# Per-chunk triangular-inverse schedule of the RWKV mixer: the second head group's first merge level interleaved with the first group's later levels on PE, ACT and DVE

A Trainium2 kernel in raw Bass, reviewed for correctness before it was run.

## The reference

~~~python
import jax
import jax.numpy as jnp
from jax import lax
import numpy as np
D_MODEL = 1024
BATCH = 1
SEQ = 1024
DEPTH = 2
DEC_BATCH = 8
DEC_SEQ = 4
PAST_LEN = 2048
PAGE_SIZE = 128
N_MIXERS = 2
N_MLA_LAYERS = (DEPTH + 1) // 2
N_RWKV_LAYERS = DEPTH // 2
N_META = 16
D_FF = 4 * D_MODEL
RMS_EPS = 1e-6
NEG_INF = -1e30
MLA_HEADS = 8
QK_NOPE = 128
QK_ROPE = 64
V_HEAD = 128
Q_LORA = 3 * D_MODEL // 8
KV_LORA = D_MODEL // 4
ROPE_THETA = 10000.0
ATTN_SCALE = (QK_NOPE + QK_ROPE) ** -0.5
Q_BLOCK = 128
RWKV_HEAD = 64
RWKV_HEADS = D_MODEL // RWKV_HEAD
DECAY_LORA = 64
AAA_LORA = 64
GATE_LORA = 128
GN_EPS = 64e-5
kernel_name = 'mla_rwkv7_hybrid_step'
def rmsnorm(x, g):
    xf = x.astype(jnp.float32)
    y = xf * lax.rsqrt(jnp.mean(xf * xf, axis=-1, keepdims=True) + RMS_EPS)
    return (y * g.astype(jnp.float32)).astype(x.dtype)
def rope(x, pos):
    half = x.shape[-1] // 2
    inv_freq = ROPE_THETA ** (-jnp.arange(half, dtype=jnp.float32) / half)
    ang = pos.astype(jnp.float32)[:, None] * inv_freq[None, :]
    cos = jnp.cos(ang)[:, None, :]
    sin = jnp.sin(ang)[:, None, :]
    xf = x.astype(jnp.float32)
    x1, x2 = xf[..., :half], xf[..., half:]
    return jnp.concatenate([x1 * cos - x2 * sin, x2 * cos + x1 * sin], axis=-1).astype(x.dtype)
def mla_project(h, pos, w_qkv_a, q_a_norm, kv_a_norm, w_q_b, w_kv_b):
    B, T, _ = h.shape
    a = h @ w_qkv_a
    c_q = rmsnorm(a[..., :Q_LORA], q_a_norm)
    c_kv = rmsnorm(a[..., Q_LORA:Q_LORA + KV_LORA], kv_a_norm)
    k_pe = rope(a[..., Q_LORA + KV_LORA:][:, :, None, :], pos)[:, :, 0]
    q = (c_q @ w_q_b).reshape(B, T, MLA_HEADS, QK_NOPE + QK_ROPE)
    q_pe = rope(q[..., QK_NOPE:], pos)
    w_uk = w_kv_b.reshape(KV_LORA, MLA_HEADS, QK_NOPE + V_HEAD)[..., :QK_NOPE]
    q_lat = jnp.einsum('bthn,chn->bthc', q[..., :QK_NOPE], w_uk)
    return q_lat, q_pe, c_kv, k_pe
def mla_output(o_lat, w_kv_b, w_o):
    B, T = o_lat.shape[:2]
    w_uv = w_kv_b.reshape(KV_LORA, MLA_HEADS, QK_NOPE + V_HEAD)[..., QK_NOPE:]
    o = jnp.einsum('bthc,chv->bthv', o_lat, w_uv).reshape(B, T, MLA_HEADS * V_HEAD)
    return o @ w_o
def mla_prompt_attend(q_lat, q_pe, c_kv, k_pe):
    B, T = q_lat.shape[:2]
    n_blk = -(-T // Q_BLOCK)
    pad = n_blk * Q_BLOCK - T
    def blocks(t):
        t = jnp.pad(t, ((0, 0), (0, pad), (0, 0), (0, 0)))
        return jnp.moveaxis(t.reshape((B, n_blk, Q_BLOCK) + t.shape[2:]), 1, 0)
    key_pos = jnp.arange(T)
    def one_block(args):
        ql, qp, start = args
        s = jnp.einsum('bqhc,bsc->bhqs', ql, c_kv) + jnp.einsum('bqhr,bsr->bhqs', qp, k_pe)
        q_pos = start + jnp.arange(Q_BLOCK)
        s = jnp.where(key_pos[None, :] <= q_pos[:, None], s.astype(jnp.float32) * ATTN_SCALE, NEG_INF)
        p = jax.nn.softmax(s, axis=-1).astype(c_kv.dtype)
        return jnp.einsum('bhqs,bsc->bqhc', p, c_kv)
    o = lax.map(one_block, (blocks(q_lat), blocks(q_pe), jnp.arange(n_blk) * Q_BLOCK))
    o = jnp.moveaxis(o, 0, 1).reshape(B, n_blk * Q_BLOCK, MLA_HEADS, KV_LORA)
    return o[:, :T]
def mla_sample_attend(q_lat, q_pe, c_new, kpe_new, c_past, kpe_past):
    S = q_lat.shape[1]
    P = c_past.shape[1]
    s_past = jnp.einsum('bqhc,bpc->bhqp', q_lat, c_past) + jnp.einsum('bqhr,bpr->bhqp', q_pe, kpe_past)
    s_new = jnp.einsum('bqhc,bsc->bhqs', q_lat, c_new) + jnp.einsum('bqhr,bsr->bhqs', q_pe, kpe_new)
    causal = jnp.arange(S)[None, :] <= jnp.arange(S)[:, None]
    s_new = jnp.where(causal, s_new.astype(jnp.float32) * ATTN_SCALE, NEG_INF)
    s = jnp.concatenate([s_past.astype(jnp.float32) * ATTN_SCALE, s_new], axis=-1)
    p = jax.nn.softmax(s, axis=-1).astype(c_new.dtype)
    return (jnp.einsum('bhqp,bpc->bqhc', p[..., :P], c_past)
            + jnp.einsum('bhqs,bsc->bqhc', p[..., P:], c_new))
def _wkv_step(S, inp):
    r, w, k, v, a, b = inp
    sa = jnp.einsum('bhvk,bhk->bhv', S, a)
    S = S * w[:, :, None, :] + sa[..., None] * b[:, :, None, :] + v[..., None] * k[:, :, None, :]
    return S, jnp.einsum('bhvk,bhk->bhv', S, r)
def rwkv7_time_mix(h, shift_prev, wkv0, mu, w_r, w_k, w_v, w_o, dw0, dw1, dw2,
                   aw0, aw1, aw2, gw1, gw2, k_k, k_a, r_k, ln_w, ln_b):
    B, T, D = h.shape
    H, N = RWKV_HEADS, RWKV_HEAD
    x_prev = jnp.concatenate([shift_prev.astype(h.dtype)[:, None], h[:, :-1]], axis=1)
    xx = x_prev - h
    xr, xw, xk, xv, xa, xg = (h + xx * mu[j] for j in range(6))
    r = xr @ w_r
    k = xk @ w_k
    v = xv @ w_v
    log_w = -jax.nn.softplus(-(dw0 + jnp.tanh(xw @ dw1) @ dw2)) - 0.5
    a = jax.nn.sigmoid(aw0 + (xa @ aw1) @ aw2)
    g = jax.nn.sigmoid(xg @ gw1) @ gw2
    def heads(t):
        return t.astype(jnp.float32).reshape(B, T, H, N)
    kk = heads(k * k_k)
    kk = kk / jnp.maximum(jnp.sqrt(jnp.sum(kk * kk, axis=-1, keepdims=True)), 1e-12)
    k = heads(k * (1.0 + (a - 1.0) * k_a))
    r, v, a = heads(r), heads(v), heads(a)
    decay = jnp.exp(-jnp.exp(heads(log_w)))
    def tm(t):
        return jnp.moveaxis(t, 1, 0)
    S_T, y = lax.scan(_wkv_step, wkv0.astype(jnp.float32),
                      (tm(r), tm(decay), tm(k), tm(v), tm(-kk), tm(kk * a)))
    y = jnp.moveaxis(y, 0, 1)
    mean = jnp.mean(y, axis=-1, keepdims=True)
    var = jnp.mean(jnp.square(y - mean), axis=-1, keepdims=True)
    y = ((y - mean) * lax.rsqrt(var + GN_EPS)).reshape(B, T, D) * ln_w.astype(jnp.float32) + ln_b.astype(jnp.float32)
    y = y + (jnp.sum(r * k * r_k.astype(jnp.float32), axis=-1, keepdims=True) * v).reshape(B, T, D)
    out = (y.astype(h.dtype) * g) @ w_o
    return out, h[:, -1], S_T
def sq_relu_mlp(x, w_up, w_down):
    u = jax.nn.relu(x @ w_up)
    return (u * u) @ w_down
def setup_inputs(seed: int = 0) -> dict:
    key = jax.random.key(seed)
    ks = iter(jax.random.split(key, 48))
    f32 = jnp.float32
    def nrm(shape, scale=1.0):
        return jax.random.normal(next(ks), shape, f32) * scale
    def uni(shape, lo, hi):
        return jax.random.uniform(next(ks), shape, f32, lo, hi)
    n_pages = PAST_LEN // PAGE_SIZE
    pool_pages = (DEC_BATCH * n_pages * 5) // 4
    page_table = jax.random.permutation(next(ks), pool_pages)[:DEC_BATCH * n_pages]
    page_table = page_table.reshape(DEC_BATCH, n_pages).astype(jnp.int32)
    NA, NR, D = N_MLA_LAYERS, N_RWKV_LAYERS, D_MODEL
    H, N = RWKV_HEADS, RWKV_HEAD
    return dict(
        x_prompt=nrm((BATCH, SEQ, D)),
        x_sample=nrm((DEC_BATCH, DEC_SEQ, D)),
        cache_kv_latent=nrm((NA, pool_pages, PAGE_SIZE, KV_LORA)),
        cache_k_rope=nrm((NA, pool_pages, PAGE_SIZE, QK_ROPE)),
        state_wkv=nrm((NR, DEC_BATCH, H, N, N), 0.3),
        state_shift=nrm((NR, DEC_BATCH, D)),
        page_table=page_table,
        meta_tokens=nrm((N_META, D)),
        norm_mix=1.0 + nrm((DEPTH, D), 0.1),
        norm_ffn=1.0 + nrm((DEPTH, D), 0.1),
        norm_final=1.0 + nrm((D,), 0.1),
        mla_w_qkv_a=nrm((NA, D, Q_LORA + KV_LORA + QK_ROPE), D ** -0.5),
        mla_q_a_norm=1.0 + nrm((NA, Q_LORA), 0.1),
        mla_kv_a_norm=1.0 + nrm((NA, KV_LORA), 0.1),
        mla_w_q_b=nrm((NA, Q_LORA, MLA_HEADS * (QK_NOPE + QK_ROPE)), Q_LORA ** -0.5),
        mla_w_kv_b=nrm((NA, KV_LORA, MLA_HEADS * (QK_NOPE + V_HEAD)), KV_LORA ** -0.5),
        mla_w_o=nrm((NA, MLA_HEADS * V_HEAD, D), (MLA_HEADS * V_HEAD) ** -0.5),
        rwkv_mu=uni((NR, 6, D), 0.0, 1.0),
        rwkv_w_r=nrm((NR, D, D), D ** -0.5),
        rwkv_w_k=nrm((NR, D, D), D ** -0.5),
        rwkv_w_v=nrm((NR, D, D), D ** -0.5),
        rwkv_w_o=nrm((NR, D, D), D ** -0.5),
        rwkv_decay_w0=uni((NR, D), -6.0, 1.0),
        rwkv_decay_w1=nrm((NR, D, DECAY_LORA), D ** -0.5),
        rwkv_decay_w2=nrm((NR, DECAY_LORA, D), 0.5 * DECAY_LORA ** -0.5),
        rwkv_a_w0=nrm((NR, D), 0.5),
        rwkv_a_w1=nrm((NR, D, AAA_LORA), D ** -0.5),
        rwkv_a_w2=nrm((NR, AAA_LORA, D), 0.5 * AAA_LORA ** -0.5),
        rwkv_g_w1=nrm((NR, D, GATE_LORA), D ** -0.5),
        rwkv_g_w2=nrm((NR, GATE_LORA, D), GATE_LORA ** -0.5),
        rwkv_k_k=0.85 + nrm((NR, D), 0.1),
        rwkv_k_a=1.0 + nrm((NR, D), 0.1),
        rwkv_r_k=nrm((NR, H, N), 0.1),
        rwkv_ln_w=1.0 + nrm((NR, D), 0.1),
        rwkv_ln_b=nrm((NR, D), 0.02),
        ffn_w_up=nrm((DEPTH, D, D_FF), D ** -0.5),
        ffn_w_down=nrm((DEPTH, D_FF, D), D_FF ** -0.5),
    )
def reference(x_prompt, x_sample, cache_kv_latent, cache_k_rope, state_wkv, state_shift, page_table,
              meta_tokens, norm_mix, norm_ffn, norm_final,
              mla_w_qkv_a, mla_q_a_norm, mla_kv_a_norm, mla_w_q_b, mla_w_kv_b, mla_w_o,
              rwkv_mu, rwkv_w_r, rwkv_w_k, rwkv_w_v, rwkv_w_o,
              rwkv_decay_w0, rwkv_decay_w1, rwkv_decay_w2,
              rwkv_a_w0, rwkv_a_w1, rwkv_a_w2, rwkv_g_w1, rwkv_g_w2,
              rwkv_k_k, rwkv_k_a, rwkv_r_k, rwkv_ln_w, rwkv_ln_b,
              ffn_w_up, ffn_w_down):
    f32 = jnp.float32
    B = x_prompt.shape[0]
    DB = x_sample.shape[0]
    meta = jnp.broadcast_to(meta_tokens.astype(x_prompt.dtype)[None], (B, N_META, D_MODEL))
    hp = jnp.concatenate([meta, x_prompt], axis=1)
    hs = x_sample
    pos_p = jnp.arange(hp.shape[1])
    pos_s = PAST_LEN + jnp.arange(hs.shape[1])
    kv_lat_p, k_rope_p, kv_lat_s, k_rope_s = [], [], [], []
    wkv_p, shift_p, wkv_s, shift_s = [], [], [], []
    for i in range(DEPTH):
        n_p = rmsnorm(hp, norm_mix[i])
        n_s = rmsnorm(hs, norm_mix[i])
        l = i // N_MIXERS
        if i % N_MIXERS == 0:
            proj = (mla_w_qkv_a[l], mla_q_a_norm[l], mla_kv_a_norm[l], mla_w_q_b[l], mla_w_kv_b[l])
            ql, qp, c_p, kp_p = mla_project(n_p, pos_p, *proj)
            y_p = mla_output(mla_prompt_attend(ql, qp, c_p, kp_p), mla_w_kv_b[l], mla_w_o[l])
            ql, qp, c_s, kp_s = mla_project(n_s, pos_s, *proj)
            c_past = cache_kv_latent[l, page_table].reshape(DB, -1, KV_LORA)
            kp_past = cache_k_rope[l, page_table].reshape(DB, -1, QK_ROPE)
            y_s = mla_output(mla_sample_attend(ql, qp, c_s, kp_s, c_past, kp_past), mla_w_kv_b[l], mla_w_o[l])
            kv_lat_p.append(c_p)
            k_rope_p.append(kp_p)
            kv_lat_s.append(c_s)
            k_rope_s.append(kp_s)
        else:
            rw = (rwkv_mu[l], rwkv_w_r[l], rwkv_w_k[l], rwkv_w_v[l], rwkv_w_o[l],
                  rwkv_decay_w0[l], rwkv_decay_w1[l], rwkv_decay_w2[l],
                  rwkv_a_w0[l], rwkv_a_w1[l], rwkv_a_w2[l], rwkv_g_w1[l], rwkv_g_w2[l],
                  rwkv_k_k[l], rwkv_k_a[l], rwkv_r_k[l], rwkv_ln_w[l], rwkv_ln_b[l])
            zero_shift = jnp.zeros((B, D_MODEL), f32)
            zero_state = jnp.zeros((B, RWKV_HEADS, RWKV_HEAD, RWKV_HEAD), f32)
            y_p, sh_p, st_p = rwkv7_time_mix(n_p, zero_shift, zero_state, *rw)
            y_s, sh_s, st_s = rwkv7_time_mix(n_s, state_shift[l], state_wkv[l], *rw)
            wkv_p.append(st_p)
            shift_p.append(sh_p)
            wkv_s.append(st_s)
            shift_s.append(sh_s)
        hp = hp + y_p
        hs = hs + y_s
        hp = hp + sq_relu_mlp(rmsnorm(hp, norm_ffn[i]), ffn_w_up[i], ffn_w_down[i])
        hs = hs + sq_relu_mlp(rmsnorm(hs, norm_ffn[i]), ffn_w_up[i], ffn_w_down[i])
    y_prompt = rmsnorm(hp, norm_final)[:, N_META:]
    y_sample = rmsnorm(hs, norm_final)
    return (y_prompt, y_sample,
            jnp.stack(kv_lat_p), jnp.stack(k_rope_p), jnp.stack(kv_lat_s), jnp.stack(k_rope_s),
            jnp.stack(wkv_p), jnp.stack(shift_p), jnp.stack(wkv_s), jnp.stack(shift_s))
_drawn_inputs = setup_inputs
def setup_inputs(seed=0):
    import zlib
    import numpy as np
    out = dict(_drawn_inputs(seed))
    spreads = {}
    factors = {'mla_q_a_norm': 3.885, 'rwkv_ln_b': 8.0}
    for name, (base, spread) in spreads.items():
        noise = np.random.default_rng([zlib.crc32(name.encode()), seed]).standard_normal(out[name].shape)
        drawn = base * np.exp(spread * noise) if base else spread * noise
        out[name] = jnp.asarray(drawn.astype(out[name].dtype))
    for name, factor in factors.items():
        out[name] = (out[name] * factor).astype(out[name].dtype)
    return out
~~~

## The kernel before

This version passed the check below.

Parts that the change does not touch are left out, as marked.

~~~python
from contextlib import ExitStack
import concourse.bass as bass
from concourse import mybir
F32 = mybir.dt.float32
F32R = mybir.dt.float32r
I32 = mybir.dt.int32
ALU = mybir.AluOpType
ACT = mybir.ActivationFunctionType
AX = mybir.AxisListType.X
P = 128
D = 1024
KT = D // P
NMETA, SEQ = 16, 1024
NP = NMETA + SEQ
DB, DS = 8, 4
ND = DB * DS
T = NP + ND
PIECES = [(0, 384), (384, 384), (768, T - 768)]
NT = 9
TAIL = T - 8 * P
EPS = 1e-6
NEG = -1e30
H, NOPE, ROPE, VH = 8, 128, 64, 128
QL, KVL = 384, 256
SCALE = float((NOPE + ROPE) ** -0.5)
QT = 104
NQ = NP // QT
PAST, PAGE = 2048, 128
NPG = PAST // PAGE
POOL = DB * NPG * 5 // 4
FF = 4096
FG = 256
NG = FF // FG
RH, RN = 16, 64
W_SCALE = float(2.718281828459045 ** -0.5)
GN_EPS = 64e-5
CH = 128
LOW, LEVELS = 4, 7
Q_ORDER = [9, 8, 0, 1, 7, 6, 2, 3, 5, 4]
PARTS = [[(j, min(4, q + 1 - j)) for j in range(0, q + 1, 4)] if q != 3 else [(0, 2), (2, 2)] for q in range(NQ)]
ATT_A = sum(-(-(q + 1) // 4) for q in range(NQ))
ATT_V = sum(len(p) for p in PARTS) + NQ // 2 - 1
HEADS_A, HEADS_V = 2 * (6 + ATT_A), 6 + 2 * (6 + ATT_V)
ROWS_AT = (0, 2, 3)
DVE_HEADS = 44
GATES = [(0, 512), (512, 256), (768, 256)]
TH, TS = T // 2, T // 4
NDG = FF // 512
SEVEN = (("A11", "11"), ("S2", "T2"), ("S3", "T3"), ("S1", "T1"), ("A12", "21"), ("A22", "T4"), ("S4", "22"))
X_1, Y_6, Z_7, W_5, X_2, Z_4, W_3 = range(7)
CHAIN = (0, 1, 2, 3, 0, 2, 3)
STEADY = [(i, s) for i in range(7) for s in range(2)]
FIRST = [(i, s) for s in range(2) for i in range(7)]
TO_ACT, TO_DVE = (X_1, X_2), (Y_6, Z_7, W_5, Z_4, W_3)
U_STEADY = [(q, s) for q in ("22", "11", "21", "12") for s in range(2)]
U_FIRST = [(q, s) for s in range(2) for q in ("22", "11", "21", "12")]
QUARTERS = ((0, 0), (0, 1), (1, 0), (1, 1))
BOTH = [(i, e) for i in range(7) for e in range(2)]
SUMS = {"T3": "22", "T1": "12", "T2": "11", "T4": "21"}
BLOCK = {"11": 0, "T2": 1, "T3": 2, "T1": 3, "21": 4, "T4": 5, "22": 6, "12": 7}
NDS = FF // 512 - 1
BLK, WPC, UPC, DPC, TPC = 4 * TH, 512, TS, 1024, 2 * TS
FEED_AT = [
# ... lines 64 to 83 left out
HEADS_AT = {"q_hi": 31328, "q_lo": 31328 + T, "k_hi": 31328 + 2 * T, "k_lo": 31328 + 3 * T, "k2_hi": 37696, "k2_lo": 37696 + T}
# ... lines 85 to 89 left out
NROW = R_SHIFT + DB
# ... lines 91 to 96 left out
TABLE, NTABLE = columns(("ident", P), ("ones", P), ("halves", P), ("rot", P), ("causal", QT), ("new_keys", DB * ND), ("same_row", P), ("group", 4), ("pair_block", 2))
MIXTAB, NMIXTAB = columns(("restart", 8 * P), ("head_cols", 34), ("head_rows", D), ("below", P), ("upto", P), ("tail_below", TAIL), ("tail_upto", TAIL), ("siblings_16", 64), ("tail_restart", TAIL), ("odd_block", 2))
NEARLY = MIXTAB["below"][0]
# ... lines 100 to 151 left out
def program(nc, A, O):
    ctx = ExitStack()
    with ctx:
        def sb(name, shape, dt=F32):
            return ctx.enter_context(nc.sbuf_tensor(name, shape, dt))
        def sem(name):
            return ctx.enter_context(nc.semaphore(name))
        bank = ctx.enter_context(nc.psum_tensor("bank", [P, 8, 512], F32))
        banks = [bank[:, i, :] for i in range(8)]
        pairs = [bank[:, first:first + 2, :] for first in (0, 4, 6, 2)]
        BA, BV = banks[0:4], banks[4:8]
        with nc.sbuf_tensor("x_hi", [P, KT, T], F32R) as x_hi:
# ... lines 164 to 169 left out
        BASE = 41700
        ARENA = BASE + NMIXTAB - NEARLY
        with ExitStack() as place:
            def piece(name, shape, dt=F32R):
                return place.enter_context(nc.sbuf_tensor(name, shape, dt))
            pass
        def exact(name, first, *dims):
            assert first % 8 == 0
            with ExitStack() as place:
                place.enter_context(nc.sbuf_tensor(f"ahead_of_{name}", [P, max(first, 8)], F32R)) if first else None
                return place.enter_context(nc.sbuf_tensor(name, [P, *dims], F32R))
# ... lines 181 to 198 left out
        FRONT_LO = KT * T
        token_hi = [exact(f"token_hi{p}", KT * at, KT, w) for p, (at, w) in enumerate(PIECES)]
        token_lo = [exact(f"token_lo{p}", FRONT_LO + KT * at, KT, w) for p, (at, w) in enumerate(PIECES)]
        WA_AT = 28080
        OUT_R = 7
# ... lines 204 to 351 left out
        DX = g(KT, T)
# ... lines 353 to 363 left out
        AR = [zx(8, 2, P)]
# ... lines 365 to 396 left out
        XE, DD = q(512), q(512)
# ... lines 398 to 400 left out
        Y = [q(D), q(D)]
# ... lines 402 to 408 left out
        MA = [ma_0, hx[:, 2048:4096]]
        RR, NR = hx[:, 4096:5120], hx[:, 5120:7168]
# ... lines 411 to 414 left out
        FT = pinv.rearrange("p k t -> p (k t)")[:, 0:2 * 8 * TAIL].rearrange("p (k a t) -> p k a t", k=8, a=2)
# ... lines 416 to 434 left out
        STATE_ORDER = (6, 7, 0, 1, 2, 3, 4, 5)
# ... lines 436 to 451 left out
        TILES = [(0, 1, 2), (3, 4, 5), (6, 7, 8)]
# ... lines 453 to 464 left out
        FRONT_W, FRONT_X, FRONT_SQ, FRONT_STD = 2 * KT, 3, NT, 3
        OUT_W, OUT_X = FRONT_W + OUT_R, FRONT_X + 3
# ... lines 467 to 478 left out
        def u_stored(eng, layer, q, g):
            us_b[layer][q].wait(eng, g, 32 if isinstance(g, int) and g == NG - 2 else None)
        halves_n = 2 * NDS
        prod_b = by_layer(sem("block_products"), 14, 14 * (NG + 4 * NDS))
# ... lines 483 to 499 left out
        pages = ctx.enter_context(nc.sbuf_tensor("pages", [1, DB * NPG], I32))
# ... lines 501 to 525 left out
        r_d = nc.dram_tensor("r_scratch", (NT, P, 8, P), F32).ap()
        k_d = nc.dram_tensor("k_scratch", (NT, P, 8, P), F32).ap()
        v_d = nc.dram_tensor("v_scratch", (NT, P, D), F32).ap()
        z_d = nc.dram_tensor("z_scratch", (P, KT, 8 * P), F32).ap()
        past_d = nc.dram_tensor("past_scratch", (DB * NPG, P, KVL + ROPE), F32).ap()
        h_d = nc.dram_tensor("hidden_scratch", (P, KT * T), F32).ap()
        u_d = nc.dram_tensor("u_scratch", (NG, 8, P, TH), F32).ap()
        MIXED = ("r", "gate", "k", "v")
# ... lines 534 to 544 left out
        def _(pe):
# ... lines 546 to 743 left out
            mark["projected"] = {}
            def project(hh, p, when):
                at, w = PIECES[p]
                product(rv, lambda j: wq[:, j, hh * 192:hh * 192 + NOPE], lambda j: cq[:, j, at:at + w], 3, w=w)
# ... lines 748 to 966 left out
            added(0, out_product_0)
            def up_group(layer, nth_group, order, before):
                f, g = space[layer], nth_group
                for i, s in order:
# ... lines 971 to 973 left out
                    if i == X_1 and before:
                        to_act_b[layer].wait(pe, g - 1, nth(before, TO_ACT, X_2, s))
                    if i == Y_6 and before:
                        to_dve_b[layer].wait(pe, g - 1, nth(before, TO_DVE, Y_6, s))
                    if i == Z_7 and before:
                        to_dve_b[layer].wait(pe, g - 1, nth(before, TO_DVE, Z_4, s))
                    if i == W_5 and before:
                        to_dve_b[layer].wait(pe, g - 1, nth(before, TO_DVE, W_3, s))
                    if i == X_2:
                        to_act_b[layer].wait(pe, g, nth(order, TO_ACT, X_1, s))
# ... lines 984 to 1101 left out
            mark["blocks"] = []
            def rates(c, w, half):
                lc_b.wait(pe, c)
                pair = [ra.bank(ahead=1), ra.bank(free=True)][::-1]
# ... lines 1106 to 1112 left out
            def sums_by_head(bank, w):
# ... lines 1114 to 1117 left out
                return ins
            def key_sums(c, w):
                sq_b.wait(pe, c)
                rv.done(sums_by_head(rv.bank(), w))
            def key_scales(c, w):
                inv_b.wait(pe, c)
                pair = [rv.bank(ahead=1), rv.bank(free=True)][::-1]
# ... lines 1125 to 1146 left out
            def big(m, token_major, between=None):
                for blk in range(4):
                    hi, lo = w_hi[blk % 2], w_lo[blk % 2]
                    pe.wait_ge(wlo_s, OUT_W + 4 * m + blk + 1)
                    for p, (at, w) in enumerate(PIECES):
                        if between is not None:
                            between(blk, p)
                        if blk == 0:
# ... lines 1155 to 1186 left out
            def first_chunk(blk, p):
                if (blk, p) == (1, 0):
                    pe.wait_ge(mixe_s, mixe_n)
                    rates(0, P, 0)
                    rates(0, P, 1)
                if (blk, p) == (2, 0):
                    key_sums(0, P)
                if (blk, p) == (2, 2):
                    key_scales(0, P)
                if (blk, p) == (3, 0):
                    before_keys(0, AR[0])
            big(2, True, first_chunk)
            meet(pe, here)
            mark["chunks_a"], mark["chunks_v"] = ra.filled.n, rv.filled.n
            def turn_b_k(c, w):
                bk_b.wait(pe, c)
                for src in (Bt, Kt):
# ... lines 1204 to 1211 left out
            def turn_bonus(w, summed_at):
                apart(a_drained, ra.filled.value(ra.filled.n - summed_at))
                b = ra.bank(free=ra.filled.n - summed_at <= 3)
                ra.done(turn(b[0:w, 0:P], bonus_rows[:, 0:w], P))
            def keep_busy(ring):
                b = ring.bank()
                mm(b[:, 0:2 * P], ident, table[:, 0:2 * P], True, True)
            def gates(c, w):
                gc_b.wait(pe, c)
                for at, n in GATES:
                    b = rv.bank()
                    rv.done(mm(b[0:w, 0:n], gc[:, 0:w], w_gate[:, at:at + n], True, True))
            def turn_z(c, w, out):
                z_b.wait(pe, c)
                for half in range(2):
# ... lines 1227 to 1243 left out
                b_b.wait(pe, 8)
                tail_halves(Bt, range(4 * d, 4 * d + 4), lambda rows, ct: ar[rows, ct, 0:1, 0:TAIL], 1)
            def b_with_r(d, ar):
                on_halves(Bt, range(4 * d, 4 * d + 4), lambda rows, ct: ar[rows, ct, 1, :], P)
            def k_with_both(d, n, ar):
                on_halves(Kt, range(4 * d + 2 * n, 4 * d + 2 * n + 2),
                          lambda rows, ct: ar[rows, ct, :, :].rearrange("p a w -> p (a w)"), 2 * P)
            def narrow(ring, drained):
                apart(ring.drained, ring.filled.value(min(ring.filled.n - drained, 3)))
                return ring.bank(free=True)
            def diagonal(h):
                return [(slice(z * 64, (z + 1) * 64), slice(h * P + z * 64, h * P + (z + 1) * 64)) for z in range(2)]
            def level_16(c, d, ma, filler):
                apart(x4_b.sem, c * x4_b.per + d + 1)
                b = narrow(rv, rv.filled.n - 3)
                for j in range(8):
                    for rows, cols in diagonal(8 * d + j):
                        ins = mm(b[rows, j * 64:(j + 1) * 64], ma[rows, cols], X4[rows, j * 64:(j + 1) * 64], True, True)
                rv.done(ins)
                w4_at = rv.filled.n
                filler()
                if d == 1:
                    keep_busy(rv)
                b = narrow(rv, w4_at)
                for j in range(8):
                    h = 8 * d + j
                    for rows, _ in diagonal(h):
                        ins = mm(b[rows, j * 32:(j + 1) * 32], W4[rows, j * 64:(j + 1) * 64], XD[rows, h * 32:(h + 1) * 32], True, True)
                rv.done(ins)
            def level_32(c, d, ma, filler):
                apart(x5_b.sem, c * x5_b.per + d + 1)
                b = narrow(ra, ra.filled.n - 3)
                for j in range(8):
                    for rows, cols in diagonal(8 * d + j):
                        ins = mm(b[rows, j * 64:(j + 1) * 64], ma[rows, cols], X5[rows, j * 64:(j + 1) * 64], True, True)
                ra.done(ins)
                w5_at = ra.filled.n
                filler()
                xt_b.wait(pe, c, d + 1)
                keep_busy(ra)
                b = narrow(ra, w5_at)
                for j in range(8):
                    for rows, cols in diagonal(j):
                        ins = mm(b[rows, j * 64:(j + 1) * 64], W5[rows, j * 64:(j + 1) * 64], XT[rows, cols], True, True)
                ra.done(ins)
            def level_64(d, ma, fillers):
                crossed_at = ra.filled.n
                fillers[2]()
                keep_busy(ra)
                b = narrow(ra, crossed_at)
                for j in range(8):
                    ins = turn(b[0:64, j * 64:(j + 1) * 64], XT[0:64, j * P:j * P + 64], 64)
                ra.done(ins)
                turned_at = ra.filled.n
                fillers[0]()
                keep_busy(ra)
                b = narrow(ra, turned_at)
                for j in range(8):
                    h = 8 * d + j
                    ins = mm(b[64:P, j * 64:(j + 1) * 64], ma[0:64, h * P + 64:(h + 1) * P], XW6[0:64, j * 64:(j + 1) * 64], True, True)
                ra.done(ins)
                w6_at = ra.filled.n
                fillers[1]()
                b = narrow(ra, w6_at)
                for j in range(8):
                    ins = mm(b[0:64, j * 64:(j + 1) * 64], XW6[64:P, j * 64:(j + 1) * 64], XT[64:P, j * P + 64:(j + 1) * P], True, True)
                ra.done(ins)
            def chunk(c, par, nth, finish=True, prepare=True, wn=P):
                ar, v, ma = AR[par], vt[par], MA[par]
                def first_sums(d):
                    s_b.wait(pe, c)
                    b = ra.bank()
                    for k in range(4):
                        mm(b[:, k * P:(k + 1) * P], ar[:, 4 * d + k, 0, :], Sm[:, 4 * d + k, :], k == 0, False, True)
                    for j in range(8):
                        h = 8 * d + j
                        ins = mm(b[:, j * RN:(j + 1) * RN], NR[:, j * 2 * P:j * 2 * P + P],
                                 v[:, h * RN:(h + 1) * RN], False, j == 7, True)
                    ra.done(ins)
                def finals(d, taken, stated):
                    keep_busy(ra)
                    ra.wait_drained()
                    b = ra.bank()
                    for j in range(8):
                        ins = mm(b[:, j * RN:(j + 1) * RN], XT[:, j * P:(j + 1) * P],
                                 P1[:, j * RN:(j + 1) * RN], True, True)
                    ra.done(ins)
                    sa_at = ra.filled.n
                    taken()
                    ra.wait_drained(ra.filled.n - sa_at)
                    b = rv.bank()
                    for k in range(4):
                        ct = 4 * d + k
                        mm(b[:, k * P:(k + 1) * P], Btok[:, ct * P:(ct + 1) * P], SA[:, k * P:(k + 1) * P], True, False)
                        ins = mm(b[:, k * P:(k + 1) * P], Ktok[:, ct * P:(ct + 1) * P], v[:, ct * P:(ct + 1) * P], False, True)
                    rv.done(ins)
                    stated()
                    b = ra.bank()
                    for k in range(4):
# ... lines 1343 to 1346 left out
                        ins = mm(b[:, j * RN:(j + 1) * RN], NR[:, j * 2 * P + P:j * 2 * P + 2 * P], v[:, h * RN:(h + 1) * RN],
                                 False, j == 7, True)
                    ra.done(ins)
                def nothing():
                    pass
                def when(flag, f):
                    return f if flag else nothing
                r_b.wait(pe, c)
                b_with_r(0, ar)
                bk_b.wait(pe, c)
                k_with_both(0, 0, ar)
                k_with_both(0, 1, ar)
                level_16(c, 0, ma, lambda: turn_b_k(c, P))
                bonus_sums(c, P)
                bonus_at = ra.filled.n
                for _ in range(2):
                    keep_busy(ra)
                level_32(c, 0, ma, lambda: turn_bonus(P, bonus_at))
                v_in[par].wait(pe, nth)
                level_64(0, ma, [when(prepare, lambda: key_sums(c + 1, wn)), lambda: first_sums(0), nothing])
                finals(0, when(prepare, lambda: rates(c + 1, wn, 0)), when(prepare, lambda: (rates(c + 1, wn, 1), key_scales(c + 1, wn))))
                b_with_r(1, ar)
                k_with_both(1, 0, ar)
                k_with_both(1, 1, ar)
                level_16(c, 1, ma, nothing)
                if finish:
                    gates(c - 1, P)
                else:
                    for _ in range(4):
                        keep_busy(ra)
                def before(d):
                    if wn == TAIL:
                        before_half_tail(AR[1 - par], d)
                    else:
                        before_half(c + 1, AR[1 - par], d)
                level_32(c, 1, ma, when(prepare, lambda: before(0)))
                level_64(1, ma, [nothing, lambda: first_sums(1), when(prepare, lambda: before(1))])
                finals(1, when(finish, lambda: turn_z(c - 1, P, Y[1 - par])), nothing)
            chunk(0, 0, 0, finish=False)
            pe.wait_ge(mixw_s, mixw_n)
            for c in range(1, 7):
                chunk(c, c % 2, c // 2)
            chunk(7, 1, 3, wn=TAIL)
            w = TAIL
            c = 8
            ar, v = AR[0], vt[0]
            seqs = [slice(0, NMETA)] + [slice(NMETA + DS * n, NMETA + DS * (n + 1)) for n in range(DB)]
            halves_of = [slice(z * RN, (z + 1) * RN) for z in range(2)]
            r_b.wait(pe, c)
            tail_halves(Bt, range(8), lambda rows, ct: ar[rows, ct, 1:2, 0:w], 1)
# ... lines 1397 to 1401 left out
            bonus_at = ra.filled.n
            turn_b_k(c, w)
            mark["tail_tokens"] = ra.filled.n
            turn_bonus(w, bonus_at)
# ... lines 1406 to 1433 left out
            mark["tail_gates"] = rv.filled.n
            turn_z(7, P, Y[1])
            def tail_sums(half, u, others):
                b = ra.bank()
# ... lines 1438 to 1518 left out
            def final(n, k):
# ... lines 1520 to 1522 left out
                if group == 0:
                    pe.wait_ge(v_drained, mark["last_adds1"] + KT)
                if group == 1:
                    pe.wait_ge(v_drained, mark["last_adds1"] + 2 * KT)
                if group == 2:
                    rv.wait_drained()
# ... lines 1529 to 1532 left out
        def _(sp):
# ... lines 1534 to 1733 left out
            for p in range(2):
                sp.wait_ge(v_drained, mark["last_adds0"] + KT * (p + 1))
                store_hidden(p)
            meet(sp, here)
# ... lines 1738 to 1821 left out
            load(zT[:, :, 0:3 * P], z_d[:, :, 0:3 * P], Tally(z_back))
            sp.wait_ge(v_drained, mark["tail_gates"])
            load(wo2[7], w[:, 7, :], wo2_t)
            zt_b.wait(sp, 7)
# ... lines 1826 to 1848 left out
        def _(pool):
# ... lines 1850 to 1877 left out
            def feed(layer):
# ... lines 1879 to 1917 left out
                def fold_quarter(q, ks=(0, KT)):
                    fold(f"squares{layer}_{q}", f.sq_of[q][ks], ks[1])
                def first_sums():
                    raw_loaded(pool, 0, 0, None, "A11")
                    sums(f.first_sums["S3"], raw_block(f, "A11"), raw_block(f, "A21"), ALU.subtract).then_inc(sum_b[0].sem, 1)
                    raw_loaded(pool, 0, 0, None, "A22")
                    sums(f.first_sums["S1"], raw_block(f, "A21"), raw_block(f, "A22"), ALU.add).then_inc(sum_b[0].sem, 1)
                    sum_b[0].wait(pool, 0, 2)
                    sums(s2t, f.first_sums["S1"], raw_block(f, "A11"), ALU.subtract).then_inc(sum_b[0].sem, 1)
                def first_splits():
                    hi, lo, _ = weight_tiles(f, None)
# ... lines 1929 to 2015 left out
            def store_z(c):
                zt_b.wait(pool, c)
                pool.dma_start(z_d[:, :, bass.ds(c * P, P)], zbuf).then_inc(z_out.sem, 16)
            def chunk(c, par, finish=True, prepare=True, wn=P):
                if finish:
                    low_b.wait(pool, c)
# ... lines 2022 to 2081 left out
        def _(act):
# ... lines 2083 to 2089 left out
            def norm(src, scratch, n, adds=None):
                for i, (at, w) in enumerate(PIECES):
                    if adds is not None:
                        act.wait_ge(v_drained, adds + KT * (i + 1))
                    lane.do(act.activation(scratch[:, 0:n, at:at + w], src[:, 0:n, at:at + w], ACT.Square), sq_t)
                if norm_t.n:
# ... lines 2096 to 2115 left out
            def round_tokens(p, turned):
                at, w = PIECES[p]
                lane.settle()
                act.wait_ge(v_drained, turned)
                act.activation(token_hi[p][:, :, :], hT[:, :, at:at + w], ACT.Copy).then_inc(xhi_s, 1)
            def round_scaled_weights(first, last):
# ... lines 2122 to 2129 left out
            def scales_out(p):
                at, w = PIECES[p]
                take(std[:, at:at + w], P, w)
            def latent_squares(src, sq, p, taken):
                at, w = PIECES[p]
                act.wait_ge(v_drained, mark["down"] + taken)
                lane.do(act.activation(sq, src[:, :, at:at + w], ACT.Square), sq_t)
            def latent_deviations(n, p, dst=None):
# ... lines 2138 to 2159 left out
            act.wait_ge(wa_s, 32)
            act.wait_ge(v_drained, 4)
            round_scaled_weights(QL, 768)
            act.wait_ge(eps_s, 1)
# ... lines 2164 to 2197 left out
            exp_t, qpe_t = Tally(exp_s), Tally(turned_s)
            def round_projected(hh, p, when, i=0):
                at, w = PIECES[p]
                for n, dst in ((mark["projected"][when, hh, p] - 1, q_hi), (mark["projected"][when, hh, p], k_hi)):
# ... lines 2202 to 2298 left out
            def feed(layer):
                f, adds = space[layer], mark[f"adds{layer}"]
                def squares_at(q, ks=(0, KT)):
                    s, l = QUARTERS[q]
                    act.wait_ge(v_drained, adds + KT * q + ks[1])
                    at = l * TH + s * TS
                    lane.do(act.activation(f.sq_of[q][ks], hT[:, ks[0]:ks[1], at:at + TS], ACT.Square), sq_t)
# ... lines 2306 to 2337 left out
                def round_tokens(g, s, n):
# ... lines 2339 to 2341 left out
                    act.activation(f.t_hi[s][name][:, :, :], f.t32[s][name], ACT.Copy).then_inc(bh_b[layer].sem, 1)
                def first_term(g, order, s, before):
                    prod_b[layer].wait(act, g, order.index((X_1, s)) + 1)
                    if before is not None:
                        to_dve_b[layer].wait(act, g - 1, nth(before, TO_DVE, W_3, s))
                    act.activation(eu[s], (BV, BA)[s][CHAIN[X_1]][:, 0:TS], ACT.Copy).then_inc(to_act_b[layer].sem, 1)
                def rectify(g, order, q, halves, rectified):
# ... lines 2349 to 2444 left out
                rectify(0, FIRST, "12", (1,), order_0)
                def group(g, before, own=None, half=None):
                    ahead, here = after_group(g, STEADY), after_group(g - 1, before)
                    first_term(g, STEADY, 0, before)
# ... lines 2449 to 2501 left out
            def squares_at(p, ks):
                at, w = PIECES[p]
                act.wait_ge(v_drained, adds_at + KT * p + ks.stop)
                lane.do(act.activation(nT[:, ks, at:at + w], hT[:, ks, at:at + w], ACT.Square), sq_t)
            act.wait_ge(norm_s, norm_t.n)
# ... lines 2507 to 2557 left out
            def decays(c, w, last=False):
                cum_b.wait(act, c)
                act.activation(pinc[:, :, 0:w], cum[:, :, 0:w], ACT.Exp, scale=-W_SCALE)
                if not last:
                    act.activation(dmid[:, 0:8], mid[:, 0:8], ACT.Exp, scale=-W_SCALE)
                    act.activation(dfirst, mid[:, 0:8], ACT.Exp, scale=W_SCALE)
                signal(act.activation(pinv[:, :, 0:w], cum[:, :, 0:w], ACT.Exp, scale=W_SCALE), dec_b)
            def decays_before(c, w):
                cumx_b.wait(act, 0)
                signal(act.activation(sw[:, :, 0:w], sw[:, :, 0:w], ACT.Exp, scale=-W_SCALE), decx_b)
            def diagonals(c, ma):
                m_b.wait(act, c)
                for i in range(4):
                    rows = slice(32 * i, 32 * i + 32)
                    act.activation(DD[rows, :].rearrange("p (h w) -> p h w", h=RH),
                                   ma[rows, :].rearrange("p (h w) -> p h w", h=RH)[:, :, 32 * i:32 * i + 32], ACT.Copy, scale=-1.0)
                signal(act.drain(), diag_b)
            def diagonals_tail():
# ... lines 2576 to 2598 left out
                    at = 32 * i % w
                    ins = act.copy(heads(dst, w)[rows, :, at:at + 32], heads(src, 32)[rows, :, :])
                return ins
            def pair_blocks(dst, src):
                for z in range(2):
                    ins = act.activation(heads(dst, 64)[:, :, 32 * z:32 * z + 32], heads(src, 32), ACT.Identity, scale=tab("pair_block")[:, z:z + 1])
                return ins
            def negated(dst, rows, cols):
                b = ring.bank()[0:rows, 0:cols]
                lane.do(act.activation(dst, b, ACT.Copy, scale=-1.0), ring.drained)
            def spread_16(c, d):
                low_b.wait(act, c)
                if not isinstance(c, int) or c > 0 or d > 0:
                    e32_b.wait(act, c, d)
                signal(pair_blocks(X4, XE[:, d * 256:(d + 1) * 256]), x4_b)
            def spread_32(c, d):
                e32_b.wait(act, c, d + 1)
                signal(pair_blocks(X5[:, 0:512], XE32), x5_b)
                signal(quadrants(XT, P, XD32), xt_b)
            def take_w_32():
                b = ring.bank()
                for rows in (32, 96):
                    ins = act.activation(heads(W5[:, 0:512], 64)[rows:rows + 32, :, 0:32], heads(b[:, :], 64)[rows:rows + 32, :, 0:32], ACT.Copy, scale=-1.0)
                lane.do(ins, ring.drained)
            def take_x_32():
                b = ring.bank()
                for rows in (0, 64):
# ... lines 2626 to 2635 left out
            def key_factors(c, w):
                clamp_b.wait(act, c)
                if isinstance(c, int) and c == 0:
                    ka_b.wait(act, 0)
                for ct in range(8):
# ... lines 2641 to 2653 left out
            def take_z(dst, w):
                for half in range(2):
                    take(dst[:, 4 * half:4 * half + 4, :], P, 4 * w, lambda b: b.rearrange("p (k w) -> p k w", k=4))
            def z_to_store(c):
                if not isinstance(c, int) or c > 0:
                    z_out.wait(act, c - 1)
                take_z(zbuf, P)
                signal(act.drain(), zt_b)
            def chunk(c, par, finish=True, prepare=True, wn=P):
                if prepare:
                    lora_columns(c + 1, wn)
                tokens(P)
                bonus_out(P)
                spread_32(c, 0)
                take_w_32()
                bonus_factors(par, P)
                if prepare:
                    square_keys(c + 1, wn)
                take_x_32()
                if finish:
                    squares(c - 1, P, Y[1 - par])
                take_turned()
                take_w_64()
                if prepare:
                    norms(c + 1, wn)
                if finish:
                    deviations(c - 1, P)
                take(P1, P, 512)
                take_x_64()
                negated(SA, P, 512)
                if prepare:
                    both_rates(c + 1, wn)
                spread_16(c, 1)
                if prepare:
                    decays(c + 1, wn, wn == TAIL)
                take(Y[par][:, 0:512], P, 512)
                if wn == TAIL:
                    decays_before(c + 1, wn)
                if prepare:
                    key_factors(c + 1, wn)
                spread_32(c, 1)
                take_w_32()
                take_x_32()
                take_turned()
                if wn == TAIL:
                    diagonals_tail()
                elif prepare:
                    diagonals(c + 1, MA[1 - par])
                take_w_64()
                take(P1, P, 512)
                take_x_64()
                negated(SA, P, 512)
                if finish:
                    z_to_store(c - 1)
                take(Y[par][:, 512:1024], P, 512)
                signal(act.drain(), y_b)
                if wn == TAIL:
                    spread_tail()
                elif prepare:
                    spread_16(c + 1, 0)
            def first_chunk(n, p):
                if (n, p) == (8, 2):
# ... lines 2716 to 2760 left out
            act.wait_ge(blank_s, 1)
            spread_16(0, 0)
            for par in range(2):
                act.wait_ge(stg_s[par], staged_n)
            chunk(0, 0, finish=False)
            for c in range(1, 7):
                chunk(c, c % 2)
# ... lines 2768 to 2813 left out
        def _(dve):
# ... lines 2815 to 3436 left out
            def masked(dst, heads, table, n):
                for z in range(2):
                    b = ring.bank()
                    lane.do(dve.tensor_tensor(dst.rearrange("p (h z w) -> p h z w", h=heads, z=2)[:, :, z, :],
                                              b[:, 0:heads * n].rearrange("p (h w) -> p h w", h=heads),
                                              table.unsqueeze(1).broadcast_to([P, heads, n]), ALU.mult), ring.drained)
            def before_keys(c, ma):
                for d in range(2):
                    masked(ma[:, d * 1024:(d + 1) * 1024], 4, mix("below"), P)
# ... lines 3446 to 3458 left out
            def k_with_both(n):
                at = MIXTAB["below"][0]
                masked(NR[:, n * 1024:(n + 1) * 1024], 2, mixtab(P, at, 2 * P), 2 * P)
            def level_16(d):
                b = ring.bank()
                lane.do(dve.tensor_tensor(heads(W4[:, 0:512], 64), heads(b[:, :], 64),
                                          mix("siblings_16").unsqueeze(1).broadcast_to([P, 8, 64]), ALU.mult), ring.drained)
            def blocks_32(c, d):
                b = ring.bank()
                lane.do(dve.tensor_tensor(XD32, XD[:, d * 256:(d + 1) * 256], b[:, 0:256], ALU.add), ring.drained)
# ... lines 3469 to 3569 left out
            def chunk(c, par, finish=True, prepare=True, wn=P):
                b_with_r()
                k_with_both(0)
                k_with_both(1)
                if finish:
                    y_b.wait(dve, c - 1)
                level_16(0)
                if finish:
                    new_summed(1)
                    lane.settle()
                if isinstance(c, int) and c == 0:
                    dve.wait_ge(zero_s, 3)
                scale_state()
                blocks_32(c, 0)
                if finish:
                    centre(c - 1, P, Y[1 - par])
                if prepare:
                    clamp(c + 1, wn)
                if finish:
                    variances(c - 1, P)
                if prepare:
                    inverse_norms(c + 1, wn)
                if finish:
                    scale_outputs(c - 1, P, Y[1 - par])
                new_taken()
                new_summed(0)
                if prepare:
                    normed_keys(c + 1, wn)
                    sums(c + 1, wn, wn == TAIL)
                b_with_r()
                k_with_both(0)
                k_with_both(1)
                level_16(1)
                if prepare:
                    a_keys(c + 1, 1 - par, wn)
                blocks_32(c, 1)
                if prepare:
                    b_keys(c + 1, wn)
                if finish:
                    gated(c - 1, P, Y[1 - par])
                if wn == TAIL:
                    before_keys_tail()
                elif prepare:
                    before_keys(c + 1, MA[1 - par])
                if prepare:
                    k_keys(c + 1, wn)
                if prepare:
                    low_inverses(c + 1)
                new_taken()
                if wn == TAIL:
                    new_summed(1)
                lane.settle()
            beats = [cum_b, clamp_b, b_b, bk_b, s_b, yc_b, var_b, scaled_b, z_b, m_b, low_b, inv_b, e32_b]
            ka_b.tally = Tally(ka_b.sem)
            for beat in beats:
# ... lines 3625 to 3644 left out
            dve.drain().then_inc(blank_s, 1)
            chunk(0, 0, finish=False)
            for c in range(1, 7):
                chunk(c, c % 2)
# ... lines 3649 to 3699 left out
            def tokens_out(t):
# ... lines 3701 to 3703 left out
                lane.settle()
                for half, (drained, banks) in enumerate(((a_drained, BA), (v_drained, BV))):
                    cols = slice(half * 512, (half + 1) * 512)
                    dve.scalar_tensor_tensor(out=yout[0:w, t, cols], in0=banks[(mark["tiles"][t][half] - 1) % 4][0:w, 0:512],
# ... lines 3708 to 3715 left out
_INS = ["x_prompt", "x_sample", "cache_kv_latent", "cache_k_rope", "state_wkv", "state_shift", "page_table",
# ... lines 3717 to 3720 left out
_OUTS = [("y_prompt", (1, SEQ, D)), ("y_sample", (DB, DS, D)), ("lat_p", (1, 1, NP, KVL)), ("rope_p", (1, 1, NP, ROPE)),
         ("lat_s", (1, DB, DS, KVL)), ("rope_s", (1, DB, DS, ROPE)), ("wkv_p", (1, 1, RH, RN, RN)),
         ("shift_p", (1, 1, D)), ("wkv_s", (1, DB, RH, RN, RN)), ("shift_s", (1, DB, D))]
def constants():
# ... lines 3725 to 3755 left out
    put("restart", np.tile(np.tile(p != 0, 8), (P, 1)))
    starts = np.r_[1, np.diff(of)] != 0
    put("tail_restart", np.tile(~starts, (P, 1)))
# ... lines 3759 to 3764 left out
    pos = np.r_[np.arange(NP), np.tile(PAST + np.arange(DS), DB)].astype(np.float32)
    ang = (freq[:, None] * pos[None, :]).astype(np.float32)
    return {"table": stays, "mixtable": mixing, "cos": np.tile(np.cos(ang), (4, 1)), "sin": np.tile(np.sin(ang), (4, 1))}
def kernel(**inputs):
# ... lines 3769 to 3775 left out
    for name, a in given.items():
        a = np.ascontiguousarray(a)
        arrays["in_" + name] = a
        ins[name] = nc.dram_tensor("in_" + name, a.shape, mybir.dt.from_np(a.dtype), kind="ExternalInput").ap()
    for name, shape in _OUTS:
        outs[name] = nc.dram_tensor("out_" + name, shape, F32, kind="ExternalOutput").ap()
# ... lines 3782 to 3785 left out
~~~

## The change

The chunk inverse is built for two groups of eight heads, and the second group's 16-wide merge used to run alone, with dummy matmuls keeping PE busy. The change splits that step into `crossed_16` and `joined_16` and slides the second group's halves into the first group's 64-level and state products, where PE would otherwise wait. ACT spreads the second group's blocks right after `tokens`, DVE drains the products in the new order, and the next chunk's `before` products become fillers in the second group's 64-level. Several `keep_busy` calls are thereby replaced with useful work.

~~~diff
--- before.py
+++ after.py
@@ -1252,20 +1252,18 @@
                 apart(ring.drained, ring.filled.value(min(ring.filled.n - drained, 3)))
                 return ring.bank(free=True)
             def diagonal(h):
                 return [(slice(z * 64, (z + 1) * 64), slice(h * P + z * 64, h * P + (z + 1) * 64)) for z in range(2)]
-            def level_16(c, d, ma, filler):
+            def crossed_16(c, d, ma):
                 apart(x4_b.sem, c * x4_b.per + d + 1)
                 b = narrow(rv, rv.filled.n - 3)
                 for j in range(8):
                     for rows, cols in diagonal(8 * d + j):
                         ins = mm(b[rows, j * 64:(j + 1) * 64], ma[rows, cols], X4[rows, j * 64:(j + 1) * 64], True, True)
                 rv.done(ins)
-                w4_at = rv.filled.n
-                filler()
-                if d == 1:
-                    keep_busy(rv)
-                b = narrow(rv, w4_at)
+                mark["crossed_16", c, d] = rv.filled.n
+            def joined_16(c, d):
+                b = narrow(rv, mark["crossed_16", c, d])
                 for j in range(8):
                     h = 8 * d + j
                     for rows, _ in diagonal(h):
                         ins = mm(b[rows, j * 32:(j + 1) * 32], W4[rows, j * 64:(j + 1) * 64], XD[rows, h * 32:(h + 1) * 32], True, True)
@@ -1288,9 +1286,10 @@
                 ra.done(ins)
             def level_64(d, ma, fillers):
                 crossed_at = ra.filled.n
                 fillers[2]()
-                keep_busy(ra)
+                if d == 1:
+                    keep_busy(ra)
                 b = narrow(ra, crossed_at)
                 for j in range(8):
                     ins = turn(b[0:64, j * 64:(j + 1) * 64], XT[0:64, j * P:j * P + 64], 64)
                 ra.done(ins)
@@ -1319,10 +1318,10 @@
                         h = 8 * d + j
                         ins = mm(b[:, j * RN:(j + 1) * RN], NR[:, j * 2 * P:j * 2 * P + P],
                                  v[:, h * RN:(h + 1) * RN], False, j == 7, True)
                     ra.done(ins)
-                def finals(d, taken, stated):
-                    keep_busy(ra)
+                def finals(d, hidden, taken, stated):
+                    hidden()
                     ra.wait_drained()
                     b = ra.bank()
                     for j in range(8):
                         ins = mm(b[:, j * RN:(j + 1) * RN], XT[:, j * P:(j + 1) * P],
@@ -1355,21 +1354,23 @@
                 b_with_r(0, ar)
                 bk_b.wait(pe, c)
                 k_with_both(0, 0, ar)
                 k_with_both(0, 1, ar)
-                level_16(c, 0, ma, lambda: turn_b_k(c, P))
+                crossed_16(c, 0, ma)
+                turn_b_k(c, P)
+                joined_16(c, 0)
                 bonus_sums(c, P)
                 bonus_at = ra.filled.n
                 for _ in range(2):
                     keep_busy(ra)
                 level_32(c, 0, ma, lambda: turn_bonus(P, bonus_at))
                 v_in[par].wait(pe, nth)
-                level_64(0, ma, [when(prepare, lambda: key_sums(c + 1, wn)), lambda: first_sums(0), nothing])
-                finals(0, when(prepare, lambda: rates(c + 1, wn, 0)), when(prepare, lambda: (rates(c + 1, wn, 1), key_scales(c + 1, wn))))
+                level_64(0, ma, [when(prepare, lambda: key_sums(c + 1, wn)), lambda: first_sums(0), lambda: crossed_16(c, 1, ma)])
+                finals(0, lambda: joined_16(c, 1), when(prepare, lambda: rates(c + 1, wn, 0)),
+                       when(prepare, lambda: (rates(c + 1, wn, 1), key_scales(c + 1, wn))))
                 b_with_r(1, ar)
                 k_with_both(1, 0, ar)
                 k_with_both(1, 1, ar)
-                level_16(c, 1, ma, nothing)
                 if finish:
                     gates(c - 1, P)
                 else:
                     for _ in range(4):
@@ -1378,11 +1379,11 @@
                     if wn == TAIL:
                         before_half_tail(AR[1 - par], d)
                     else:
                         before_half(c + 1, AR[1 - par], d)
-                level_32(c, 1, ma, when(prepare, lambda: before(0)))
-                level_64(1, ma, [nothing, lambda: first_sums(1), when(prepare, lambda: before(1))])
-                finals(1, when(finish, lambda: turn_z(c - 1, P, Y[1 - par])), nothing)
+                level_32(c, 1, ma, nothing)
+                level_64(1, ma, [when(prepare, lambda: before(1)), lambda: first_sums(1), when(prepare, lambda: before(0))])
+                finals(1, lambda: [keep_busy(ra) for _ in range(3)], when(finish, lambda: turn_z(c - 1, P, Y[1 - par])), nothing)
             chunk(0, 0, 0, finish=False)
             pe.wait_ge(mixw_s, mixw_n)
             for c in range(1, 7):
                 chunk(c, c % 2, c // 2)
@@ -2607,10 +2608,12 @@
                 b = ring.bank()[0:rows, 0:cols]
                 lane.do(act.activation(dst, b, ACT.Copy, scale=-1.0), ring.drained)
             def spread_16(c, d):
                 low_b.wait(act, c)
-                if not isinstance(c, int) or c > 0 or d > 0:
-                    e32_b.wait(act, c, d)
+                if d == 1:
+                    act.wait_ge(v_drained, mark["crossed_16", c, 0])
+                elif c > 0:
+                    act.wait_ge(v_drained, mark["crossed_16", c - 1, 1])
                 signal(pair_blocks(X4, XE[:, d * 256:(d + 1) * 256]), x4_b)
             def spread_32(c, d):
                 e32_b.wait(act, c, d + 1)
                 signal(pair_blocks(X5[:, 0:512], XE32), x5_b)
@@ -2662,8 +2665,9 @@
             def chunk(c, par, finish=True, prepare=True, wn=P):
                 if prepare:
                     lora_columns(c + 1, wn)
                 tokens(P)
+                spread_16(c, 1)
                 bonus_out(P)
                 spread_32(c, 0)
                 take_w_32()
                 bonus_factors(par, P)
@@ -2682,19 +2686,18 @@
                 take_x_64()
                 negated(SA, P, 512)
                 if prepare:
                     both_rates(c + 1, wn)
-                spread_16(c, 1)
+                spread_32(c, 1)
                 if prepare:
                     decays(c + 1, wn, wn == TAIL)
                 take(Y[par][:, 0:512], P, 512)
                 if wn == TAIL:
                     decays_before(c + 1, wn)
+                take_w_32()
+                take_x_32()
                 if prepare:
                     key_factors(c + 1, wn)
-                spread_32(c, 1)
-                take_w_32()
-                take_x_32()
                 take_turned()
                 if wn == TAIL:
                     diagonals_tail()
                 elif prepare:
@@ -3582,29 +3585,29 @@
                 scale_state()
                 blocks_32(c, 0)
                 if finish:
                     centre(c - 1, P, Y[1 - par])
+                level_16(1)
                 if prepare:
                     clamp(c + 1, wn)
                 if finish:
                     variances(c - 1, P)
                 if prepare:
                     inverse_norms(c + 1, wn)
                 if finish:
                     scale_outputs(c - 1, P, Y[1 - par])
+                xt_b.wait(dve, c, 1)
+                blocks_32(c, 1)
                 new_taken()
                 new_summed(0)
                 if prepare:
                     normed_keys(c + 1, wn)
                     sums(c + 1, wn, wn == TAIL)
                 b_with_r()
                 k_with_both(0)
                 k_with_both(1)
-                level_16(1)
                 if prepare:
                     a_keys(c + 1, 1 - par, wn)
-                blocks_32(c, 1)
-                if prepare:
                     b_keys(c + 1, wn)
                 if finish:
                     gated(c - 1, P, Y[1 - par])
                 if wn == TAIL:
~~~

## The check

The check is the build for the chip, then a run in the instruction-level simulator with its race detector on. The run must end, and the outputs must be finite and agree with the reference within bounds. The ways it can end:

A. it passes
B. a data race: two accesses to the same memory (SBUF, PSUM or DRAM) that nothing orders, a PSUM bank conflict among them
C. a semaphore race: a wait that different increments can meet, or an increment or clear that is not ordered with a wait and can change what the wait sees
D. deadlock or hang: instructions wait on each other for ever, whether the build finds the cycle, the simulator stops, or the run times out
E. NaN or inf turns up in an output or on the way
F. wrong values: finite, but they differ from the reference by more than the check allows
G. a read of memory that was never written or still holds another tile's data, or an access out of bounds
H. the build refuses the kernel: no space, an operand or instruction that the hardware rules do not allow, or a check of the builder such as low-precision accumulation
I. the chip stops the program with an error

## The review, before the run

**rv ring order.** PE fills and DVE drains must agree one for one.
- PE now fills: b 2, k 2, k 2, crossed(0), joined(0), crossed(1), `key_sums`, joined(1), state(0), `key_scales` 2, b 2, k 2, k 2, gates 3, before(0) 2, before(1) 2, state(1).
- DVE now drains: `b_with_r`, two `k_with_both`, `level_16(0)`, `blocks_32(c, 0)`, `level_16(1)`, `clamp`, `blocks_32(c, 1)`, `new_taken`, `normed_keys`, `b_with_r`, two `k_with_both`, `gated`, `before_keys`, `new_taken`.
- These match if `clamp` is the hidden `key_sums` drain; only `inverse_norms` could replace it, in the same slot. `level_64` calls `fillers[2]` before `fillers[0]`, so before(0) still precedes before(1).

**ra ring order.** ACT moves `take_w_32` and `take_x_32` ahead of `key_factors`, which drains no ra bank in the lines shown. Order is unchanged.

**Bank reuse.** For `joined_16(c, 1)`, one fill (`key_sums`) lies between, so `narrow` waits for `v_drained` at the crossed mark. That also covers the four-bank limit. State(0) and `key_scales` need only older drains.

**X4.** ACT rewrites it while PE may still read it. `act.wait_ge(v_drained, mark["crossed_16", c, 0])` closes d = 1, and `mark["crossed_16", c - 1, 1]` closes the next chunk. Both marks exist, since the PE block is traced before ACT. `x4_b` rises 2c+1, then 2c+2, matching `c * x4_b.per + d + 1`.

**W4.** `level_16(1)` follows `blocks_32(c, 0)`, which has drained joined(0), so PE has finished with W4.

**XD32 and XE32.** `blocks_32(c, 1)` overwrites what `spread_32(c, 0)` reads. The new `xt_b.wait(dve, c, 1)` orders it: the `xt_b` signal is on ACT's last read in that routine.

**XT and X5.** `spread_32(c, 1)` follows `negated(SA, P, 512)`, so PE's last XT read for group 0 is complete. The crossed 32 product was drained long before. Its e32 wait is met by `blocks_32(c, 1)`, now ahead of state(0).

**XE and XD.** `low_inverses(c + 1)` still follows both drains that prove their readers are done.

**Deadlock, first half.**
- ACT's `spread_16(c, 1)` waits for `level_16(0)`, whose PE product precedes `turn_b_k`. DVE's `y_b` wait is for the previous chunk.
- DVE at `level_16(1)` needs PE past the first 32 level, which needs `e32_b` from the earlier `blocks_32(c, 0)`. ACT's `squares` wants `centre`, which is still earlier.
- DVE at `blocks_32(c, 1)` needs PE past x64, hence ACT's `take_w_64`. That precedes `norms` and `deviations`, so there is no cycle.

**Deadlock, second half.**
- Numbering b, k, k as 1 to 6, gates 7 to 9 need drains 3 to 5, all before `a_keys`.
- The 32 level no longer holds before(0) between its products, so `key_factors` after `take_x_32` cannot block itself.
- `diagonals` wants all of `before_keys`. Before(1) follows the turn on PE and needs no later ACT work.

**Edge trips.** Chunk 0 has no gates and no `y_b` wait. Chunk 7 uses the tail forms in the same slots. `spread_16(8, 0)` is never called, and no mark is missing.

**Same-engine DVE order.** `a_keys` loses the `level_16(1)` wait ahead of it. PE's k fills already waited for the `key_scales` drain, and `dec_b` follows `cum_b`.

**Numerics.** The same products use the same operands, with no accumulation across the moved steps. The joined product writes all 256 columns DVE reads.

**Least trusted place.** The allocations of X4, W4, X5, W5 and XW6 are in lines left out. The old serial schedule would have allowed them, or a finishing scratch, to share bytes. Now X4 of group 1 lives beside X5 of group 0, and W4 beside XW6. Sharing would be a data race. Separate names, the blanked buffers and the explicit `xt_b` wait suggest separate storage.

Chances: A 0.73, B 0.12, C 0.01, D 0.05, E 0.01, F 0.04, G 0.01, H 0.02, I 0.01.

Forecast: A

## The result

The version passed the check. It also gave the right result on a Trainium2 chip.

## Which parts matter

Each of these was run through the same check:

- the change without its part at lines 3586 to 3606 (from `if prepare:`) of the kernel before: failed with a data race ("RaceCondition: Single-core race (core 0) / WRITE(arena) without proper synchronization with prior op WRITE(arena) which is DVE instruction #1757, but this WRITE is only synchronized with DVE instructions through #1754. / Prior Instruction I-23312 : DVE TensorTensor wait:S[v_drained]>=408 out=[dt.float32@arena_set+21344:[[42166, 128], [1, 512]]] in=[dt.float32@arena_set+21344:[[42166, 128], [1, 512]], dt.float32@arena_set+29920:[[42166, 128], [1, 512]]] op=AluOpType.add  update:S[dve_order]++1")

## Why

The version holds because the three engines move the second head group's 16-wide level together. The shared v ring (`rv` on PE, drained on DVE) carries no tags. The n-th fill is simply read by the n-th drain.

**Ring pairing.** Take two banks for each `b_with_r` and each `k_with_both`. For `k_with_both`, `masked` shows two; the `b_with_r` drain is left out. In a chunk with gates, PE fills:
- 1 to 6: b, k, k
- 7: crossed(0); 8: joined(0); 9: crossed(1)
- 10: `key_sums`; 11: joined(1); 12: state(0)
- 13 and 14: `key_scales`; 15 to 20: b, k, k
- 21 to 23: gates; 24 to 27: before; 28: state(1)

The new DVE `chunk` drains in that order, if the routines left out (`clamp`, `inverse_norms`, `new_taken`, `normed_keys`, `gated`) drain what the review takes them to: `level_16(0)`, `blocks_32(c, 0)`, `level_16(1)`, the key sums, `blocks_32(c, 1)`, `new_taken`, and on.

**What the run with a part left out decides.** Lines 3586 to 3606 cover the whole DVE reorder. Without it, DVE drains in the old order against the new fills. On the count above both sides still make 28, so totals agree, but slots 9 to 20 mean different things:
- Slot 9 (crossed) is read as key sums.
- Slot 10 (key sums) is read by `new_taken`.
- Slots 19 and 20 (k products) are read by `level_16(1)` and `blocks_32(c, 1)`.

That version failed with a data race. The message shows the earlier write, a DVE in-place add 512 wide that waits for `v_drained` at 408. It does not print the later writer, so the path from shifted slots to that pair is not pinned down.

**X4 reuse.** ACT overwrites X4, which PE reads in the crossed product. `act.wait_ge(v_drained, mark["crossed_16", c, 0])` waits until DVE has drained that product, and `mark["crossed_16", c - 1, 1]` does the same into the next chunk. The second wait may be redundant: before the next chunk's write ACT also drains `ra` fills that PE issues after that product (`take_turned`, for one), and matmuls complete in program order. The same may hold for the first wait through `tokens`, whose body is left out. Neither removal was run.

**W4 reuse.** `level_16(1)` rewrites W4 after `blocks_32(c, 0)` has drained the product that read it. Swapping those two calls would pair each with the other's slot (not run).

**XD32 reuse.** `blocks_32(c, 1)` rewrites XD32 after `xt_b.wait(dve, c, 1)`, and the `xt_b` signal is on ACT's read of XD32. PE gives a second order: it runs `xt_b.wait(pe, c, d + 1)` in `level_32` before it issues `joined_16(c, 1)`, whose bank that DVE add waits for. Whether DVE's own wait is needed is not run.

**Fillers.** `level_64` calls `fillers[2]` first, so `[before(1), first_sums(1), before(0)]` still fills before(0) first, and `before_keys` drains d = 0 first. Listing them the other way would put each half's products into the other half of `ma`, giving wrong values (not run).

**ACT order.** `key_factors` now follows `take_x_32`. PE moved before(0) out of the gap between the two 32-level products. If before(0) depends on `key_factors`, the old filler place would have closed a cycle: PE's joined 32 product stands after before(0), and ACT's `take_x_32` stands before `key_factors` (dependence left out, not run).

**Not settled.** Only the whole DVE part was removed. The PE part, the ACT part and each single wait were not tried alone. Where the buffers lie is left out; the pass and the run on a chip are the only evidence shown that their longer overlap is safe.

## On a chip

The result states that this version also gave the right result on a Trainium2 chip, so the usual open question is closed for that run only. The Trainium skill's page on PSUM says that two engines in one bank and quadrant at once raise an error or give wrong data without the hardware arbitrating, so other timings rest on the waits in the code.

## The review in hindsight

The forecast was right. The step that decided it was the first: "PE fills and DVE drains must agree one for one", followed by a listing of both sides. The run without the DVE part fits this, since it leaves the old drain order against the new fills and fails, though the path to the reported race is not pinned down.

One step was thinner than it looked. The review says of `blocks_32(c, 1)` overwriting XD32: "The new `xt_b.wait(dve, c, 1)` orders it". That is true, but PE's own `xt_b.wait(pe, c, d + 1)` stands before `joined_16(c, 1)` in code order and already orders the same pair through the bank. The review later used the wait's presence as a hint of separate storage, and a wait that may be redundant is weak support for that. Its 0.12 for a data race rested on placements that are left out, which was fair.

## What to carry to other kernels

When a change reorders the fills of a shared PSUM ring, list fills and drains side by side, slot by slot, for a whole trip. Equal totals do not prove the pairing: by the count here both orders came to 28 a chunk, yet the version with the old drain order failed with a data race. Treat the producer's and consumer's reorders as one change, and check each scratch buffer again for what now orders its next write after its last read.
